# A change to a kernel

A Trainium2 kernel in raw Bass. Each change is traced through the code before it is run; then its result is given, and at the end why.

## The inputs

From the reference program:

~~~python
D_MODEL = 1024
BATCH = 1
SEQ = 1024
DEPTH = 1
CHUNK = 64
D_MIX = D_MODEL
D_MLSTM = D_MIX // 2
D_POOL = D_MIX - D_MLSTM
N_MLSTM_HEADS = 4
HEAD_DIM = D_MLSTM // N_MLSTM_HEADS
POOL_WINDOWS = (2, 4, 8, 16)
N_POOL_GROUPS = len(POOL_WINDOWS)
POOL_GROUP_DIM = D_POOL // N_POOL_GROUPS
CONV_WIDTH = 4
D_FF = 4 * D_MODEL
OFF_Q = 0
OFF_K = OFF_Q + D_MLSTM
OFF_V = OFF_K + D_MLSTM
OFF_G = OFF_V + D_MLSTM
OFF_O = OFF_G + 2 * N_MLSTM_HEADS
OFF_P = OFF_O + D_MLSTM
D_IN = OFF_P + D_POOL
ALPHA = (2.0 * DEPTH) ** 0.25
BETA = (8.0 * DEPTH) ** -0.25
LN_EPS = 1e-5
_first_inputs = first_inputs
_narrow_inputs = first_inputs
N_META = 16
Q_BLOCK = 128
D_CONV = 512
CONV_WIDTH_2 = 31
N_HEADS = 8
QK_NOPE = 64
QK_ROPE = 32
V_HEAD = 64
D_ATTN = N_HEADS * V_HEAD
Q_LORA = 384
KV_LORA = 256
ROPE_THETA = 10000.0
D_MIX_2 = D_CONV + D_ATTN
D_IN_2 = 2 * D_CONV + Q_LORA + KV_LORA + QK_ROPE
D_FF_2 = 2816
FFN_CONV_WIDTH = 3
EPS = 1e-6
NEG = -1e30
D_MIX_3 = 2 * D_MODEL
def setup_inputs(seed=0):
    out = dict(first_inputs(seed))
    for name, value in second_inputs(seed + 1).items():
        if name != "x":
            out[name + "_2"] = value
    for name, value in third_inputs(seed + 2).items():
        if name != "x":
            out[name + "_3"] = value
    return out
def setup_inputs(seed=0):
    import zlib
    import numpy as np
    out = dict(_drawn_inputs(seed))
    spreads = {}
    factors = {}
    for name, (base, spread) in spreads.items():
        noise = np.random.default_rng([zlib.crc32(name.encode()), seed]).standard_normal(out[name].shape)
        drawn = base * np.exp(spread * noise) if base else spread * noise
        out[name] = __import__('jax').numpy.asarray(drawn.astype(out[name].dtype))
    for name, factor in factors.items():
        out[name] = (out[name] * factor).astype(out[name].dtype)
    return out
~~~

## The kernel

This version passes the check below. Parts that the changes do not touch are left out, as marked.

~~~python
from contextlib import ExitStack
import numpy as np
import concourse.bass as bass
from concourse import mybir
P = 128
S = 1024
D = 1024
DC = D // P
META = 16
WIDE = 1044
F32, F32R = mybir.dt.float32, mybir.dt.float32r
ACT, ALU, AX = mybir.ActivationFunctionType, mybir.AluOpType, mybir.AxisListType
# ... lines 13 to 16 left out
THREE = [(0, 348), (348, 348), (696, 348)]
# ... lines 18 to 21 left out
H2, QK, NOPE, ROPE = 8, 96, 64, 32
# ... lines 23 to 49 left out
class Lane:
    def __init__(self, e, own):
        self.e, self.own, self.tail, self.seen = e, own, None, {}
    def wait_ge(self, stream, value):
        if self.seen.get(stream.name, 0) < value:
            self.seen[stream.name] = value
            self.e.wait_ge(stream.sem, stream.base + value)
    def settle(self):
        if self.tail is not None:
            self.wait_ge(*self.tail)
# ... lines 60 to 68 left out
    def tt(self, out, a, b, op, inc=None):
        self.mark(self.e.tensor_tensor(out, a, b, op), inc)
    def ts(self, out, a, s1, s2, op0, op1, inc=None):
# ... lines 72 to 75 left out
    def stt(self, out, a, s, b, op0, op1, inc=None):
        self.mark(self.e.scalar_tensor_tensor(out, a, s, b, op0, op1), inc)
    def scan(self, out, a, b, first, op0, op1, inc=None):
        self.mark(self.e.tensor_tensor_scan(out, a, b, first, op0, op1), inc)
    def reduce(self, out, a, op, inc=None, negate=False):
        self.mark(self.e.tensor_reduce(out, a, AX.X, op, negate=negate), inc)
    def reciprocal(self, out, a, inc=None):
        self.mark(self.e.reciprocal(out, a), inc)
    def dcopy(self, out, a, inc=None):
        self.mark(self.e.tensor_copy(out, a), inc)
    def memset(self, out, value, inc=None):
        self.mark(self.e.memset(out, value), inc)
    def act(self, out, a, func, bias=0.0, scale=1.0, accum=None, inc=None):
        if accum is None:
            self.mark(self.e.activation(out, a, func, bias=bias, scale=scale), inc)
        else:
            self.mark(self.e.activation(out, a, func, bias=bias, scale=scale, accum_out=accum), inc)
    def copy(self, out, a, inc=None):
        self.mark(self.e.copy(out, a), inc)
    def mm(self, products, inc, transpose=False):
        for out, lhsT, rhs, start, stop in products:
            if transpose:
                ins = self.e.transpose(out, lhsT, rhs)
            else:
                ins = self.e.matmul(out, lhsT, rhs, start=start, stop=stop, skip_group_check=True)
        self.mark(ins, inc)
# ... lines 102 to 104 left out
def advance(steps, n):
    for _ in range(n):
        if next(steps, None) is None:
            return
def drain(steps):
    for _ in steps:
        pass
# ... lines 112 to 117 left out
class Core:
    def __init__(self, nc, ctx, dram):
        self.nc, self.ctx, self.dram, self.streams, self.totals = nc, ctx, dram, {}, {}
# ... lines 121 to 130 left out
        self.products, self.finished, self.at = {}, [], {}
# ... lines 132 to 135 left out
        self.res = sb("res", [P, DC, WIDE])
# ... lines 137 to 142 left out
        self.ps = ctx.enter_context(nc.psum_tensor("psum", [P, 8, 512], F32))
# ... lines 144 to 154 left out
    def sbuf(self, name, shape, dt=F32, ctx=None):
        return (ctx or self.ctx).enter_context(self.nc.sbuf_tensor(name, shape, dt))
# ... lines 157 to 165 left out
        before = []
# ... lines 167 to 175 left out
        self.products[key] = p
        return p, before
    def view(self, p, rows=slice(0, P)):
        return self.ps[rows, p.first:p.first + p.width, 0:p.cols]
    def product(self, t, key, chunks, hi, lo, pieces, ready, parts=1):
        p, before = self.claim(key, len(pieces), pieces[0][1], parts)
# ... lines 182 to 185 left out
        for i, (t0, m) in enumerate(pieces):
            for k in range(len(chunks)):
# ... lines 188 to 198 left out
                last = i == len(pieces) - 1
# ... lines 200 to 211 left out
        before = []
# ... lines 213 to 219 left out
        self.products[key] = p
# ... lines 221 to 273 left out
    def label(self, name):
        self.at[name] = (self.tiles_done, len(self.finished))
# ... lines 276 to 305 left out
        a.act(out, out, ACT.Exp, scale=-0.5, inc=inc)
    def root_newton(self, v, out, scratch, sums, n, eps, inc=None, sums_taken=None):
# ... lines 308 to 313 left out
        v.tt(out, out, scratch, ALU.mult, inc=inc)
# ... lines 315 to 342 left out
        v.tt(x, x, mean, ALU.subtract, inc=self.centred)
# ... lines 344 to 350 left out
        v.stt(x, x, self.k.column(gain, k), root, ALU.mult, ALU.mult, inc=self.scaled)
# ... lines 352 to 354 left out
        v.ts(x, x, self.k.column(shift, k), None, ALU.add, None, inc=self.scaled)
class Mixer1:
# ... lines 357 to 377 left out
        self.q_in, self.k_in, self.q_t, self.k_t = T[3], T[4], T[5], T[6]
        self.v_f, self.v_t, self.m_bc, self.floor, self.prob = T[7], T[8], T[9], T[10], T[11]
# ... lines 380 to 382 left out
        self.size_f, self.softplus, self.rows = s("gate_size"), s("gate_softplus"), s("gate_rows")
# ... lines 384 to 387 left out
        self.score, self.shifted, self.exped = s("scores"), s("weights_shifted"), s("weights_exp")
        self.weighted, self.summed = s("scores_weighted"), s("values_summed")
        self.w_total, self.w_summed = s("weights_total"), s("weights_summed")
        self.size_den, self.copied, self.h_half = s("denominator_size"), s("values_copied"), s("h_half")
# ... lines 392 to 411 left out
        k, products = self.k, []
# ... lines 413 to 447 left out
    def pe_attend(self, t, h, fill):
        k, ps = self.k, self.k.ps
# ... lines 450 to 459 left out
        def scores(i):
            half, j, t0, w = self.BLOCKS_OF[i]
            if i < 2:
                t.wait_ge(self.silu, 2 * h + 1)
                t.wait_ge(self.k_ready, h + 1)
                t.wait_ge(self.spread_out, 4 * h + 3 + i)
            else:
                t.wait_ge(self.weighted, 12 * h + i - 1)
            t.mm([(ps[:, 4 + i % 2, 0:w], self.k_t[:, j * P:(j + 1) * P], self.q_t[:, t0:t0 + w], True, True)], self.score)
# ... lines 469 to 475 left out
        for i, (half, j, t0, w) in enumerate(self.BLOCKS_OF):
# ... lines 477 to 480 left out
            first, last = i in (0, 4), i in (3, 11)
# ... lines 482 to 485 left out
            if first:
                t.wait_ge(self.mixed, h)
                t.wait_ge(self.copied, 2 * h + half)
# ... lines 489 to 501 left out
    def pe(self, t):
        k, ps = self.k, self.k.ps
        self.pe_first(t)
        k.label("gates")
        drain(self.head_products(t, 0))
# ... lines 507 to 512 left out
        for h in range(H1):
            fill = self.head_products(t, h + 1) if h + 1 < H1 else self.pool_products(t)
            self.pe_attend(t, h, fill)
            drain(fill)
# ... lines 517 to 530 left out
    def act_products(self, a, name):
        k = self.k
        for p in k.since(self.act_at, name):
            n, h = p.key[0], p.key[-1]
            k.cast(a, p.tiles)
            if n == "gates":
                continue
            a.wait_ge(*p.done)
            if n in "qk":
                a.wait_ge(self.conv, 2 * h)
                a.copy(halves_of((self.q_in if n == "q" else self.k_in)[:, 3:3 + S]), k.view(p), inc=p)
            elif n == "v":
                a.wait_ge(self.v_turned, 2 * h)
                a.copy(halves_of(self.v_f[:, 0:S]), k.view(p), inc=p)
            elif n == "o":
                a.wait_ge(self.mixed, h - 1)
                a.act(halves_of(self.o_sig[h % 2][:, 0:S]), k.view(p), ACT.Sigmoid, inc=p)
            elif n == "pool":
                a.copy(halves_of(self.mix[:, 4 + h, 0:S]), k.view(p), inc=p)
        k.cast(a, k.at[name][0])
# ... lines 551 to 557 left out
    def act_attend(self, a, h):
        k, ps = self.k, self.k.ps
# ... lines 560 to 568 left out
        def exp(i):
            pr = self.prob[:, (i % 2) * 512:(i % 2) * 512 + self.BLOCKS_OF[i][3]]
            a.wait_ge(self.shifted, 12 * h + i + 1)
# ... lines 572 to 606 left out
        a.act(e_row, e_row, ACT.Exp, scale=-1.0)
# ... lines 608 to 661 left out
    def dve_quotient(self, v, h, half):
# ... lines 663 to 672 left out
        v.wait_ge(self.copied, 2 * h + half + 1)
        v.tt(self.hbuf[:, sl], self.m_bc[:, sl], self.floor[:, sl], ALU.mult, inc=self.h_half)
        yield True
    def dve_attend(self, v, h):
        k, ps = self.k, self.k.ps
# ... lines 678 to 705 left out
        drain(first_half)
        drain(self.dve_quotient(v, h, 1))
# ... lines 708 to 719 left out
        k, ps, work = self.k, self.k.ps, self.work
# ... lines 721 to 749 left out
        v.tt(B, i_row, A, ALU.subtract, inc=self.rows)
        v.settle()
        v.scan(M, one_row, B, 0.0, ALU.mult, ALU.max, inc=self.rows)
        v.settle()
        v.tt(AM, A, M, ALU.add, inc=self.rows)
# ... lines 755 to 771 left out
class Ffn1:
# ... lines 773 to 801 left out
    def sp(self, d):
# ... lines 803 to 810 left out
        for i in range(2):
# ... lines 812 to 814 left out
            c0, c1 = (0, META + 512) if i == 0 else (META + 512, WIDE)
# ... lines 816 to 819 left out
        k, m_ready, products = self.k, self.mixer.m_ready, []
# ... lines 821 to 868 left out
    def pe(self, t):
# ... lines 870 to 872 left out
        drain(self.pe_out(t, 0, 3))
        k.label("out1")
        fill = self.pe_out(t, 1)
        self.pe_norm(t, 0, self.squares, fill, self.NORM1[0], "1")
        drain(fill)
# ... lines 878 to 881 left out
        fill = rows(0)
        self.pe_norm(t, 1, self.squares, fill, self.NORM1[1], "1")
        drain(fill)
        k.label(("apply 1", 1))
        drain(rows(1))
        k.label(("group", 0))
        for g in range(FF1 // 4 - 1):
            for j in range(4 * g + (4 if g == 0 else 2), 4 * g + 6):
                drain(self.pe_hidden(t, j, None))
            drain(self.pe_project(t, g))
            k.label(("group", g + 1))
        for j in range(FF1 - 2, FF1):
            drain(self.pe_hidden(t, j, None))
        k.label("norm 2")
        drain(self.pe_project(t, 7, 0))
# ... lines 897 to 901 left out
        fill = self.pe_project(t, 7, 1)
# ... lines 903 to 911 left out
        for c in range(5):
            advance(fill, self.NORM2[3])
            if c == 4:
                drain(fill)
# ... lines 916 to 928 left out
    def act_products(self, a, name):
        k = self.k
        for p in k.since(self.act_at, name):
            if p.key[0] != "ff1":
                k.cast(a, p.tiles)
                continue
            _, j, half = p.key
            e = self.event[j, half]
            r = self.tmp[:, j % 2, :] if half is None else self.tmp[:, j % 2, 512 * half:512 * half + 512]
            h = self.h_hi[:, j % 6, :] if half is None else self.h_hi[:, j % 6, 512 * half:512 * half + 512]
            k.cast(a, p.tiles)
            a.wait_ge(*p.done)
            a.wait_ge(self.h_ready, e - 1)
            a.act(halves_of(r) if half is None else r, k.view(p) if half is None else k.ps[:, p.first, 0:512], ACT.Relu, inc=p)
            a.wait_ge(self.h_squared, e + 1)
            if j >= 6:
                group = next(g for g in range(8) if j - 6 in self.rows_of(g))
                a.wait_ge(*k.products["ff2", group, 7, None].done)
            a.copy(h, r, inc=self.h_rounded)
        k.cast(a, k.at[name][0])
# ... lines 949 to 1015 left out
    def dve_products(self, v, name):
        k = self.k
        for p in k.since(self.dve_at, name):
            if p.key[0] == "out1":
                _, i, m = p.key
# ... lines 1021 to 1026 left out
            elif p.key[0] == "ff1":
                _, j, half = p.key
# ... lines 1029 to 1035 left out
            else:
                _, g, m, half = p.key
# ... lines 1038 to 1069 left out
    def dve(self, v):
# ... lines 1071 to 1104 left out
        self.dve_products(v, ("sum 2", 0))
        self.dve_products(v, ("mean 2", 0))
        for c in range(8):
            self.norm.dve_centre(v, 2, c, row(0, c), self.mean2)
            self.dve_products(v, ("square 2", 0, c))
# ... lines 1110 to 1112 left out
        for c in range(5):
            scale_2(0, c + 1)
            split_2(0, c)
            self.dve_products(v, ("apply 2", 0, c))
# ... lines 1117 to 1131 left out
PIECES2 = [(0, 400, (0, 1, 2, 3)), (400, 384, (4, 5, 6)), (784, 256, (7, 8))]
CHUNKS2 = [(h, p, b) for h in range(H2) for p, (_, _, tiles) in enumerate(PIECES2) for b in range(tiles[-1] + 1)]
A_HEAD = len(CHUNKS2) // H2
class Mixer2:
    TAPS = dict(gate=[(0, 0), (1, 5), (1, 5), (1, 5)], a=(5, 5, 5, 0), row=(4, 5, 4, 5, 5), rot=2, kv=1, q=2)
    ROUND_AT = 8
    SCORE_AT = {10: 3, 11: 8, 12: 2, 13: 7, 14: 1, 15: 6, 16: 4, 17: 5}
# ... lines 1139 to 1141 left out
    def __init__(self, core, ffn):
        self.k, self.ffn, s = core, ffn, core.s
        self.total = ffn.total2
        with ffn.kept, ExitStack() as ctx:
            self.mix = core.sbuf("mix_2", [P, 8, WIDE], ctx=ctx)
            self.u_pad = core.sbuf("u_padded", [P, 4, CONV2 - 1 + WIDE], ctx=ctx)
            work = core.sbuf("work_2", [P, 3, WIDE], ctx=ctx)
# ... lines 1149 to 1161 stand in the diff
        plain = core.x_plain
        self.keys = [plain[:, 1, 5, :], plain[:, 1, 6, :], plain[:, 1, 7, :]]
        self.q_t = [work[:, WIDE * i:WIDE * i + WIDE] for i in range(2)]
        self.keys_r, self.q_r = [core.x_hi[:, 5 + i, :] for i in range(2)], core.x_hi[:, 7, :]
        self.A = [self.u_pad[:, c, 0:WIDE] for c in range(4)]
# ... lines 1167 to 1170 left out
        self.heads_set = s("heads_buffers_set")
        self.q_rounded = s("queries_rounded")
        self.scored, self.shifted, self.inverted = s("scores_2"), s("softmax_shift"), s("softmax_inverse")
        self.filled, self.copied = s("ring_bank_filled"), s("ring_bank_copied")
        self.weighed, self.o_copied, self.o_out = s("values_weighed"), s("head_copied"), s("head_out")
# ... lines 1176 to 1180 left out
    def sp(self, d):
# ... lines 1182 to 1186 left out
        d.wait_ge(self.weighed, len(CHUNKS2))
        d.wait_ge(self.o_out, 3 * H2)
        for i in range(4):
            d.dma(k.res[:, 2 * i:2 * i + 2, :], dram["spill_2"][:, 2 * i:2 * i + 2, :], self.h0_back[i])
    def early_taps(self):
        return sum(sum(x) if isinstance(x, tuple) else x for x in (*self.TAPS["gate"], self.TAPS["a"], self.TAPS["row"], self.TAPS["rot"],
# ... lines 1193 to 1196 left out
    def pe_branch(self, t):
        k = self.k
        for _ in range(CONV2 * 4 + 2):
            yield True
        for n, summed in enumerate((1, 8, 13)):
            t.wait_ge(self.u_step_v, summed)
            self.u_ring.append([])
            for t0, m in THREE:
                r, bank = self.pe_ring(t)
                t.mm([(k.ps[:, bank, 0:m], k.ones[:, :], self.A[0][:, t0:t0 + m], True, True)], self.filled)
# ... lines 1207 to 1210 left out
    def act_sums(self, a, n, out, scale):
        for r, (t0, m) in zip(self.u_ring[n], THREE):
            a.wait_ge(self.filled, r + 1)
# ... lines 1214 to 1216 left out
        for _ in range(CONV2 * 4 + 2):
# ... lines 1218 to 1292 left out
    def act_u_row(self, a, c):
        a.wait_ge(*self.k.products["q2", 7, 2].done)
        a.wait_ge(*self.k.products["keys", 3, 2].done)
# ... lines 1296 to 1302 left out
        p, before = k.claim(key, 3, 348)
# ... lines 1304 to 1307 left out
    def pe_in(self, t, key, cols):
        drain(self.k.product(t, key, [block_of("w_in_2", c, cols) for c in range(8)], self.k.hi, self.k.lo, THREE,
# ... lines 1310 to 1314 left out
    def pe_first(self, t):
        k, x2_ready, products = self.k, self.ffn.x2_ready, []
        for name, col in (("gate", 512), ("a", 0)):
# ... lines 1318 to 1323 left out
            products.append((p, tile))
        def step(p, tile, i, c):
            t.wait_ge(k.w_ready, 4 * tile + c // 2 + 1)
            t0, m = THREE[i]
# ... lines 1328 to 1343 left out
    def pe_ring(self, t, freed=None):
# ... lines 1345 to 1347 left out
        if freed is None:
            self.copies += 1
            freed = (self.copied, self.copies)
        self.ring_freed.append(freed)
        return r, 3 + r % 3
    def pe_values(self, t):
        k = self.k
        yield from k.moving_product(t, "v2", [("w_ukv_2", c * P, P, [(0, 2 * j * P + 64, 64), (64, (2 * j + 1) * P + 64, 64)])
                                              for c in range(2) for j in range(4)],
                                    [k.x_hi[:, 3 + c, :] for c in range(2)], [k.x_lo[:, 3 + c, :] for c in range(2)],
                                    [0] + [META + n * P for n in range(8)], lambda c: (self.p_ready, c + 1))
    def pe_keys(self, t, j, bank=None):
        k = self.k
        yield from k.product_by_piece(t, ("keys", j), [("w_ukv_2", c * P, P, [(0, 2 * j * P, 64), (64, (2 * j + 1) * P, 64)]) for c in range(2)],
                                      lambda c: k.x_hi[:, 3 + c, :], lambda c: k.x_lo[:, 3 + c, :], THREE, lambda c: [(self.p_ready, c + 1)],
                                      1, bank)
    def pe_queries(self, t, h, bank=None):
        k, c = self.k, h * QK
        yield from k.product_by_piece(t, ("q2", h), [("w_uq_2", b * P, P, [(0, c, 64), (64, c + 64, 32), (96, c + 80, 16), (112, c + 64, 16)])
                                                     for b in range(3)], k.hi, k.lo, THREE, lambda b: [(self.p_ready, 3 + b)], 2, bank)
# ... lines 1368 to 1375 stand in the diff
        return META if i in (4, 8) else 0
    def scores(self, i):
        b, nk = (0 if i > 4 else 2), META + i * P - self.first_col(i)
        return self.k.ps[:, b:b + -(-nk // 512), :].rearrange("p a b -> p (a b)")[:, 0:nk]
    def small_scores(self):
        return self.k.ps[:, 2, 144:144 + 16 * len(self.SMALL)]
    def pe_score(self, t, h, i):
        n, q0 = self.items, self.first_key(i)
        self.items += 1
# ... lines 1385 to 1391 stand in the diff
        if n >= 2:
            t.wait_ge(self.shifted, n - 1)
# ... lines 1394 to 1401 stand in the diff
                         for x, j in enumerate(self.SMALL)]
        t.mm(products, self.scored)
    def pe_row(self, t, h, p):
        r, bank = self.pe_ring(t)
        self.rows[h, p] = r
        t.wait_ge(self.shifted, 8 * h + (8 if p else 5))
        products, c = [], 0
        for i in PIECES2[p][2]:
            w = P if i else META
            column = self.neg_max[:, h % 2, i:i + 1] if i else self.neg_max[:, h % 2, 9:10]
            products.append((self.k.ps[0:1, bank, c:c + w], column, self.ident_r[:, 0:w], True, True))
            c += w
        t.mm(products, self.filled)
    def chunk(self, c):
        h, p, b = CHUNKS2[c]
        t0, m, tiles = PIECES2[p]
        q0 = max(t0, self.first_key(b))
        return slice(0, P if b else META), q0, t0 + m - q0
    def pe_chunk(self, t, c):
        h, p, b = CHUNKS2[c]
        rows, q0, m = self.chunk(c)
        r, bank = self.pe_ring(t)
# ... lines 1424 to 1434 stand in the diff
        c0 = q0 - PIECES2[p][0]
# ... lines 1436 to 1442 stand in the diff
        return 3 * CHUNKS2[c][0] + CHUNKS2[c][1]
    def columns(self, u):
        m = PIECES2[u % 3][1]
        return [(x, min(P, m - x * P)) for x in range(-(-m // P))]
    def pe_column(self, t, u):
        r, bank = self.pe_ring(t, (self.inverted, u + 1))
        self.sums_ring.append(r)
        t.wait_ge(self.o_copied, u + 1)
        raw = self.o_raw[u % 2]
        t.mm([(self.k.ps[0:w, bank, x:x + 1], raw[64:65, x * P:x * P + w], self.k.ident[64:65, 64:65], True, True)
              for x, w in self.columns(u)], self.filled, transpose=True)
    def pe_spread(self, t, u):
        r, bank = self.pe_ring(t, (self.o_out, u + 1))
        self.spread_ring.append(r)
        t.wait_ge(self.inverted, u + 1)
        t.mm([(self.k.ps[0:64, bank, x * P:x * P + w], self.inverse[0:w, u % 2, x:x + 1].broadcast_to([w, 64]), self.k.ident[0:w, 0:w], True, True)
              for x, w in self.columns(u)], self.filled, transpose=True)
    def pe(self, t):
        k = self.k
        self.ring_freed, self.copies, self.items, self.u_ring = [], 0, 0, []
        self.rows, self.chunk_ring, self.sums_ring, self.spread_ring = {}, [], [], []
# ... lines 1464 to 1474 left out
        for c in (2, 3):
            self.pe_gate(t, c)
        advance(branch, self.early_taps())
        k.label("latents")
        drain(self.pe_values(t))
# ... lines 1480 to 1498 stand in the diff
            if h + 1 < H2 and s in self.ROW_AT:
                for p in self.ROW_AT[s]:
                    self.pe_row(t, h + 1, p)
            advance(branch, self.taps(c))
            if self.ended(c - 2) is not None:
                self.pe_column(t, self.ended(c - 2))
            if self.ended(c - 4) is not None:
# ... lines 1506 to 1511 left out
        t.wait_ge(self.shifted, 8 * H2)
        for freed in self.ring_freed[-3:]:
            t.wait_ge(*freed)
        for n, first in (("uo", 0), ("oo", 4)):
            for m in range(8):
                drain(k.product(t, (n, m), [block_of("w_out_2", first + c, m * P) for c in range(4)],
                                lambda c: k.x_hi[:, first + c, :], lambda c: k.x_lo[:, first + c, :], THREE,
# ... lines 1519 to 1527 left out
    def rms_parts(self):
        return [(lambda x: halves_of(x[:, META:META + S]), self.k.ps[:, 6:8, :]), (lambda x: x[:, 0:META], self.total[:, 0:META])]
    def act_gate(self, a, c):
        p = self.k.products["gate", c]
        self.k.cast(a, p.tiles)
        if c == 0:
# ... lines 1534 to 1541 left out
            a.act(self.rms[:, 0:META + S], self.rms[:, 0:META + S], ACT.Exp, scale=-0.5, inc=self.rms_guess)
# ... lines 1543 to 1545 left out
        a.act(self.sig, self.sig, ACT.Sigmoid, inc=self.gate_sig)
        self.k.cast(a, self.k.products["a", c].tiles)
    def act_squares(self, a, rows):
        k = self.k
        for n, i in enumerate(rows):
# ... lines 1551 to 1557 left out
    def act_products(self, a, name):
        k = self.k
        for p in k.since(self.act_at, name):
            kind, n, i = p.key if len(p.key) == 3 else (*p.key, None)
            k.cast(a, p.tiles)
            a.wait_ge(*p.done)
            cols = None if i is None else slice(THREE[i][0], THREE[i][0] + THREE[i][1])
            bank = k.ps[:, p.first, :]
            if kind == "v2":
                rows = slice(0, P if n else META)
                a.wait_ge(self.p_ready, 2)
                a.copy(self.v_t[rows, n, :, 0:64], bank[rows, :].rearrange("p (h c) -> p h c", h=H2), inc=p)
            elif kind == "keys":
                if n:
                    a.wait_ge(self.filled, self.last_chunk(2 * n - 2))
                    a.wait_ge(self.scored, 16 * n)
                for x in range(2):
                    rows = bank[64 * x:64 * x + 64, 0:p.cols]
                    a.act(self.keys[(2 * n + x) % 3][0:64, cols], rows, ACT.Copy, scale=QK ** -0.5)
                    a.act(self.keys_r[x][0:64, cols], rows, ACT.Copy, scale=QK ** -0.5, inc=p if x else None)
            else:
                if n >= 2:
                    a.wait_ge(self.filled, self.last_chunk(n - 2))
                a.copy(self.q_t[n % 2][0:64, cols], bank[0:64, 0:p.cols], inc=p)
        k.cast(a, k.at[name][0])
    def last_chunk(self, h):
        return self.chunk_ring[A_HEAD * h + A_HEAD - 1] + 1
    def act_round(self, a, h):
# ... lines 1586 to 1588 left out
        a.copy(self.q_r[0:QK, 0:META + S], self.q_t[h % 2][0:QK, 0:META + S], inc=self.q_rounded)
    def act_row(self, a, h, p):
        r, (t0, m, _) = self.rows[h, p], PIECES2[p]
        a.wait_ge(self.filled, r + 1)
        a.copy(self.q_t[h % 2][QK:QK + 1, t0:t0 + m], self.k.ps[0:1, 3 + r % 3, 0:m], inc=self.copied)
    def act_exp(self, a, c):
# ... lines 1595 to 1601 stand in the diff
        a.wait_ge(self.weighed, c + 1)
        a.wait_ge(self.o_out, u - 1)
        a.copy(self.o_raw[u % 2][0:65, 0:m], self.k.ps[0:65, 6, 0:m], inc=self.o_copied)
    def act_o_row(self, a, c):
        k, A = self.k, self.A
        a.wait_ge(self.o_out, 6 * (c + 1))
# ... lines 1608 to 1610 left out
        a.wait_ge(self.filled, self.last_chunk(H2 - 1))
        a.wait_ge(*k.products["keys", 3, 2].done)
        a.act(k.x_hi[:, 4 + c, :], self.M[4 + c], ACT.Copy, scale=k.column("attn_out_g_2", c), inc=self.m_rounded)
    def act(self, a):
# ... lines 1615 to 1625 left out
            self.act_gate(a, c)
        advance(branch, self.early_taps())
        a.wait_ge(*k.products["a", 3].done)
        for n, i in enumerate((3, 4, 0, 1, 2)):
            a.wait_ge(self.part, n + 1)
            a.copy(k.x_hi[:, i, :], self.T[i], inc=self.p_rounded)
# ... lines 1632 to 1637 stand in the diff
        self.act_exp(a, 1)
        for c in range(len(CHUNKS2)):
            h, s = divmod(c, A_HEAD)
            if c + 2 < len(CHUNKS2):
                self.act_exp(a, c + 2)
            self.act_products(a, ("fill", c))
# ... lines 1644 to 1649 left out
            if self.ended(c) is not None:
# ... lines 1651 to 1654 left out
        drain(branch)
# ... lines 1656 to 1661 left out
        for m in range(8):
# ... lines 1663 to 1665 left out
            a.act(self.T[9] if m else self.T[8], k.res[:, m, :], ACT.Square, inc=self.h_square)
# ... lines 1667 to 1670 left out
    def act_out_row(self, a, m):
        k = self.k
        a.wait_ge(*k.products["uo" if m < 4 else "oo", 7].done)
        a.act(k.x_hi[:, m, :], k.res[:, m, :], ACT.Copy, scale=k.column("ffn_norm_g_2", m), inc=self.n_rounded)
# ... lines 1675 to 1721 left out
        v.tt(thirds_of(self.T[i]), k.view(p), thirds_of(self.rms), ALU.mult, inc=p)
# ... lines 1723 to 1726 left out
    def dve_normed(self, v, key, rows, nth, name):
        self.dve_root(v, key, self.T[11], self.sig, nth, len(rows) * P)
        for n, i in enumerate(rows):
            v.stt(self.T[i], self.T[i], self.k.column(name, n), self.T[11], ALU.mult, ALU.mult, inc=self.part)
    def dve_rotate_keys(self, v):
# ... lines 1732 to 1741 left out
        v.stt(out[64:96, :], out[64:96, :], QK ** -0.5, self.rms[64:96, :], ALU.mult, ALU.mult)
    def dve_products(self, v, name):
        k = self.k
        for p in k.since(self.dve_at, name):
            if p.key[0] == "q2":
                _, h, i = p.key
                cols = slice(THREE[i][0], THREE[i][0] + THREE[i][1])
                parts = self.rot_parts
                v.wait_ge(*p.done)
                if h >= 2:
                    v.wait_ge(self.filled, self.last_chunk(h - 2))
                v.settle()
                v.tt(parts[64:128, :], k.ps[64:128, p.first, 0:p.cols], self.rope_t[64:128, cols], ALU.mult)
                v.settle()
                v.tt(self.q_t[h % 2][64:96, cols], parts[64:96, :], parts[96:128, :], ALU.add, inc=p)
    def dve_heads(self, v):
        v.settle()
        for keys in self.keys:
            v.dcopy(keys[64:96, :], self.k_rot[64:96, :], inc=self.heads_set)
            v.memset(keys[96:97, :], 1.0, inc=self.heads_set)
        for keys in self.keys_r:
# ... lines 1763 to 1773 stand in the diff
        to = self.neg_max[:, h % 2, :]
# ... lines 1775 to 1785 stand in the diff
        r = self.sums_ring[u]
        v.wait_ge(self.filled, r + 1)
        if u >= 2:
            v.wait_ge(self.filled, self.spread_ring[u - 2] + 1)
        whole = [x for x, w in self.columns(u) if w == P]
# ... lines 1791 to 1794 left out
    def dve_head_out(self, v, u):
        r, (t0, m, _), h = self.spread_ring[u], PIECES2[u % 3], u // 3
        rows = slice(64 * (h % 2), 64 * (h % 2) + 64)
        v.wait_ge(self.filled, r + 1)
# ... lines 1799 to 1808 left out
    def dve_out_row(self, v, m):
        k = self.k
        v.wait_ge(self.n_rounded, m + 1)
        v.stt(k.x_lo[:, m, :], k.res[:, m, :], k.column("ffn_norm_g_2", m), k.x_hi[:, m, :].bitcast(F32), ALU.mult, ALU.subtract,
              inc=self.n_ready)
    def dve(self, v):
# ... lines 1815 to 1820 left out
        for n, i in enumerate((3, 4)):
# ... lines 1822 to 1827 left out
        for n, i in enumerate((0, 1, 2)):
# ... lines 1829 to 1834 left out
            advance(branch, self.TAPS["a"][c])
        for n, i in enumerate((3, 4, 0, 1, 2)):
            v.wait_ge(self.p_rounded, n + 1)
            v.tt(k.x_lo[:, i, :], self.T[i], k.x_hi[:, i, :].bitcast(F32), ALU.subtract, inc=self.p_ready)
        self.dve_heads(v)
        self.dve_at = [k.at["latents"][1]]
# ... lines 1841 to 1846 stand in the diff
            self.dve_products(v, ("fill", c))
            if h + 1 < H2 and s in self.SCORE_AT:
                self.dve_max(v, item)
                item += 1
            advance(branch, self.taps(c))
            if self.ended(c - 2) is not None:
                self.dve_inverse(v, self.ended(c - 2))
            if self.ended(c - 4) is not None:
# ... lines 1855 to 1859 left out
        drain(branch)
        for c in range(4):
            self.dve_o_row(v, c)
        for m in range(8):
            p, x = k.products["uo", m], k.res[:, m, :]
# ... lines 1865 to 1868 left out
        for m in range(8):
            p, x = k.products["oo", m], k.res[:, m, :]
# ... lines 1871 to 1883 left out
class Ffn2:
    RING = 5
    def __init__(self, core, mixer):
        self.k, self.mixer, s = core, mixer, core.s
        with ExitStack() as ctx:
            self.h_hi = core.sbuf("h2_hi", [P, self.RING, S], F32R, ctx=ctx)
            self.h_lo = core.sbuf("h2_lo", [P, self.RING, S], F32R, ctx=ctx)
# ... lines 1891 to 1906 left out
    def pe(self, t):
        k = self.k
        for g, (js, ks) in enumerate(self.groups):
            for j in js:
                for i in range(2):
                    drain(k.product(t, ("up", j, i), [block_of("w_ffn_up_2", c, i * FF2 * P + j * P) for c in range(8)], k.hi, k.lo, FFN2,
                                    lambda c, _: [(self.mixer.n_ready, c + 1)]))
            last = g == len(self.groups) - 1
            if last:
                self.pe_first_two(t, g, ks)
            for m in range(2 if last else 0, 8):
                drain(k.product(t, ("down", g, m), [block_of("w_ffn_down_2", c, m * P) for c in ks],
# ... lines 1919 to 1925 left out
        k, products = self.k, []
# ... lines 1927 to 1943 left out
    def act(self, a):
        k = self.k
        a.wait_ge(self.mixer.n_ready, 8)
        a.wait_ge(self.mixer.rms_sum, 4)
        k.root_guess(a, thirds_of(self.rms[:, :]), k.view(k.products["h rms",]), D, EPS, self.guess)
        for g, (js, ks) in enumerate(self.groups):
            last = g == len(self.groups) - 1
            for j in js:
                for i in range(2):
                    k.cast(a, k.products["up", j, i].tiles)
                a.wait_ge(self.convolved, j + 1)
                a.act(self.conv[:, 0, :], self.conv[:, 0, :], ACT.Silu, inc=self.silu)
                a.wait_ge(self.gated, j + 1)
                if j >= self.RING:
                    a.wait_ge(*k.products["down", self.group_of[j - self.RING], 7].done)
                a.copy(self.h_hi[:, j % self.RING, :], self.conv[:, 0, :], inc=self.h_rounded)
            for m in range(8):
                k.cast(a, k.products["down", g, m].tiles)
                if last:
                    x = k.real(m)
                    a.wait_ge(self.h_ready, FF2)
                    a.wait_ge(*k.products["down", g, m].freed)
                    a.wait_ge(self.total, 2 * (m - 1))
                    a.act(self.up[:, 0, 0:S] if m else self.conv[:, 0, :], x, ACT.Square, inc=self.square)
                    a.act(self.up[:, 1, 0:S] if m else self.conv[:, 1, :], x, ACT.Square, scale=k.column("final_norm_g_2", m), inc=self.square)
                    a.wait_ge(*k.products["up", FF2 - 1, 1].done)
                    a.act(k.x_hi[:, m, 0:S], x, ACT.Copy, scale=self.gains[:, m:m + 1], inc=self.x3_rounded)
    def dve(self, v):
# ... lines 1972 to 1978 left out
        for g, (js, ks) in enumerate(self.groups):
            last = g == len(self.groups) - 1
# ... lines 1981 to 2018 left out
class Mixer3:
# ... lines 2020 to 2086 left out
    def pe_next_head(self, t, h):
        if h < H3:
            yield from self.pe_in(t, ("q3", h), OFF3["q"] + h * P)
            yield from self.pe_in(t, ("k3", h), OFF3["k"] + h * P)
            yield from self.pe_in(t, ("bv", 2 * h), OFF3["bv"] + 2 * h * P)
    def pe_turn(self, t, src, nth):
        ps = self.k.ps
# ... lines 2094 to 2097 left out
    def pe_sgu(self, t):
        k, ps = self.k, self.k.ps
        for g in range(8):
            drain(self.pe_in(t, ("v3", g), OFF3["v"] + g * P))
        k.label("v3")
        fill = self.pe_first_gates(t)
# ... lines 2104 to 2114 left out
        drain(fill)
        k.label("v3 normed")
        fill = iter(())
        for g in range(8):
# ... lines 2119 to 2130 left out
            drain(fill)
# ... lines 2132 to 2134 left out
        ps, n, rows = self.k.ps, c // 2, slice(64 * (c % 2), 64 * (c % 2) + 64)
# ... lines 2136 to 2150 left out
    def pe_gla(self, t):
        k, ps = self.k, self.k.ps
        drain(self.pe_next_head(t, 0))
        k.label(("next", 0))
        for h in range(H3):
# ... lines 2156 to 2166 left out
            drain(fill)
# ... lines 2168 to 2204 left out
            if h == 3:
# ... lines 2206 to 2208 left out
                drain(fill)
# ... lines 2210 to 2215 left out
            drain(fill)
# ... lines 2217 to 2224 left out
    def act_products(self, a, name):
        k = self.k
        for p in k.since(self.act_at, name):
            k.cast(a, p.tiles)
            n, i = p.key[0], p.key[-1]
            if n in ("v3", "u3", "s3", "bg"):
                out, func = {"v3": (self.M[i % 8], ACT.Gelu), "u3": (self.u_g[i % 2], ACT.Gelu), "s3": (self.s_g[i % 2], ACT.Silu),
                             "bg": (self.g[i % 2], ACT.Silu)}[n]
                a.wait_ge(*p.freed)
                a.act(out, out, func, inc=self.active)
                self.activated[p.key] = self.active.count
        k.cast(a, k.at[name][0])
# ... lines 2237 to 2241 left out
        k, ps = self.k, self.k.ps
# ... lines 2243 to 2266 left out
        k, ps = self.k, self.k.ps
# ... lines 2268 to 2339 left out
    def act(self, a):
        k, ps = self.k, self.k.ps
        self.act_at, self.activated = [k.at["ffn 2"][1]], {}
        k.cast(a, k.at["ffn 2"][0])
        a.wait_ge(self.ffn.moments, 2)
        k.root_guess(a, halves_of(self.rms), ps[:, 4:6, :], D, EPS, self.guess)
        a.wait_ge(self.scale_ready, 1)
        k.root_guess(a, self.rms2, self.tmp, D, EPS, self.guess)
        self.act_sgu(a)
        self.act_gla(a)
    def dve_products(self, v, name):
# ... lines 2351 to 2390 left out
        k, ps = self.k, self.k.ps
# ... lines 2392 to 2426 left out
        ps = self.k.ps
# ... lines 2428 to 2442 left out
    def dve_gla(self, v):
        k, ps = self.k, self.k.ps
# ... lines 2445 to 2451 left out
        for h in range(H3):
# ... lines 2453 to 2495 left out
            if h == 3:
                drain(steps)
# ... lines 2498 to 2515 left out
        drain(self.dve_half_root(v, 1))
# ... lines 2517 to 2553 left out
        k, ps = self.k, self.k.ps
# ... lines 2555 to 2569 left out
class Out3:
    A_ROWS = [2, 3, 4, 0, 1, 5, 6, 7]
    ROWS = [0, 1, 2, 3, 4, 5, 10, 11, 6, 7, 12, 8, 9, 13, 14, 15]
    def __init__(self, core, mixer, out):
        self.k, self.mixer, self.out, s = core, mixer, out, core.s
        with ExitStack() as ctx:
# ... lines 2576 to 2579 left out
            last = core.sbuf("last_scratch", [P, 2, 512], ctx=ctx)
# ... lines 2581 to 2585 left out
        self.copied, self.square, self.added, self.summed = s("y_copied"), s("y_square"), s("y_total"), s("y_summed")
# ... lines 2587 to 2636 left out
        k, products = self.k, []
# ... lines 2638 to 2661 left out
    def pe(self, t):
        k = self.k
        k.label("mix 3")
        drain(self.pe_half(t, 0))
        k.label("half 3")
        self.pe_sum(t, 0)
        fill = self.pe_half(t, 1)
# ... lines 2669 to 2673 left out
        drain(fill)
        k.label("end")
        self.pe_sum(t, 1)
    def act_products(self, a, name):
        k = self.k
        for p in k.since(self.act_at, name):
            _, i, m = p.key
            n = 8 * i + m
            k.cast(a, p.tiles)
            x = k.res[:, m, 512 * i:512 * i + 512]
            a.wait_ge(*p.done)
            a.wait_ge(self.a_ready, 8)
            a.wait_ge(self.mixer.b_out, 10)
            a.copy(x, k.ps[:, p.first, 0:512], inc=p)
            a.settle()
            a.wait_ge(self.summed, i)
            a.wait_ge(self.added, 7 * i + m - 1)
            a.act(self.sq if m else self.total, x, ACT.Square, inc=self.square)
        k.cast(a, k.at[name][0])
# ... lines 2693 to 2705 left out
    def act(self, a):
        k = self.k
        self.act_at = [k.at["last sum"][1]]
        k.cast(a, k.at["mix 3"][0])
        self.act_products(a, "half 3")
        a.wait_ge(self.summed, 1)
        k.root_guess(a, self.root(0)[0], k.ps[:, 6, :], D, EPS, self.guess)
        self.act_products(a, "rest 3")
        for c in range(8):
            self.act_products(a, ("post", c))
        self.act_products(a, "end")
        a.wait_ge(self.summed, 2)
        k.root_guess(a, self.root(1)[0], k.ps[:, 7, :], D, EPS, self.guess)
    def dve_products(self, v, name):
        k = self.k
        for p in k.since(self.dve_at, name):
            _, i, m = p.key
            v.wait_ge(self.square, 8 * i + m + 1)
            if m:
                v.settle()
                v.tt(self.total, self.total, self.sq, ALU.add, inc=self.added)
# ... lines 2727 to 2748 left out
def build(nc, dram, out):
    ctx = ExitStack()
    with ctx:
        core = Core(nc, ctx, dram)
# ... lines 2753 to 2760 left out
        with nc.Block() as block:
            @block.tensor
            def _(e):
# ... lines 2764 to 2767 left out
            def _(e):
# ... lines 2769 to 2772 left out
            def _(e):
# ... lines 2774 to 2777 left out
            def _(e):
                core.pool(Lane(e, None))
            @block.sync
            def _(e):
# ... lines 2782 to 2789 left out
    for i, (name, row, rows, cols) in enumerate(blocks):
        src = inputs[name][0]
        for to, start, n in cols:
# ... lines 2793 to 2837 left out
~~~

## The check

Each version is built for the chip and then run in the instruction-level simulator with its race detector on. The run must end, and the outputs must be finite and agree with the reference within bounds. A version can fail by a data race, a semaphore race, a deadlock, NaN or inf, wrong values, a read of memory that it has not written, or a refusal by the build. The simulator fills memory that was never written with NaN and refuses most reads of bytes that still belong to an earlier tile. The race detector takes semaphore waits and drains, with what follows from them, as order. Queue order serves between TensorE's matmuls and transposes, except in the row-tile case below; on another engine it does not order a compute instruction's write after an earlier compute instruction's read, whatever the distance. It also counts as data races, when nothing orders them, two engines on one PSUM bank and 32-partition quadrant, reads included; two matmuls from different row tiles of one tiling mode into one bank and quadrant; and two Pool instructions in which different Q7 cores both read or both write the same 16 partitions, the cores being counted from each operand's start partition. A wait on an engine's compute instruction covers its earlier compute instructions. Most reads of SBUF or PSUM bytes last written under another tensor's name are refused, padding included.

## Change 1, to the kernel above

~~~diff
--- before.py
+++ after.py
@@ -1149,13 +1149,14 @@
             self.neg_max = core.sbuf("softmax_shift_columns", [P, 2, 12], F32R, ctx=ctx)
             self.ident_r = core.sbuf("identity_rounded", [P, P], F32R, ctx=ctx)
             self.inverse = core.sbuf("softmax_inverse_columns", [P, 2, 4], ctx=ctx)
-            self.mask = core.sbuf("chunk_mask", [1, 2 * P], F32R, ctx=ctx)
+            self.own_max = core.sbuf("own_chunk_shift", [P, 9], ctx=ctx)
         self.M = [self.mix[:, i, :] for i in range(8)]
         self.T = T = [core.res[:, i, :] for i in range(8)] + [work[:, i, :] for i in range(3)] + [self.total[:, :]]
         self.rms, self.comp_total, self.sig = T[8], T[9], T[10]
         self.k_rot, self.rope_t = self.M[6], self.M[7]
         res, work = core.res[:, :, :].rearrange("p a b -> p (a b)"), work[:, :, :].rearrange("p a b -> p (a b)")
         self.probs = [res[:, 400 * i:400 * i + 400] for i in range(4)]
+        self.diagonal_probs = [res[:, 2400 + 400 * i:2800 + 400 * i] for i in range(3)]
         self.o_raw = [res[:, 1600 + 400 * i:2000 + 400 * i] for i in range(2)]
         self.v_t = res[:, 3672:8352].rearrange("p (n h c) -> p n h c", n=9, h=H2)
         self.rot_parts = work[:, 2688:3036]
@@ -1368,8 +1369,18 @@
     def pe_next_head(self, t, h):
         if h < H2:
             if h % 2 == 0:
-                yield from self.pe_keys(t, h // 2, 7)
-            yield from self.pe_queries(t, h, 7)
+                keys = self.pe_keys(t, h // 2, 7)
+                for _ in THREE:
+                    advance(keys, 2)
+                    yield True
+                drain(keys)
+            queries = self.pe_queries(t, h, 7)
+            for _ in THREE:
+                advance(queries, 2)
+                yield True
+                advance(queries, 1)
+                yield True
+            drain(queries)
     def first_key(self, i):
         return META + (i - 1) * P if i else 0
     def first_col(self, i):
@@ -1385,7 +1396,7 @@
         if n == 0:
             for m in range(9):
                 t.wait_ge(*self.k.products["v2", m].freed)
-            t.wait_ge(self.heads_set, 12)
+            t.wait_ge(self.heads_set, 13)
         for m in range(3):
             t.wait_ge(*self.k.products["keys", h // 2, m].freed)
         t.wait_ge(self.q_rounded, h + 1)
@@ -1394,8 +1405,7 @@
         out, q, keys, k0 = self.scores(i), self.q_r, self.keys_r[h % 2], self.first_col(i)
         nk = META + i * P - k0
         edges = sorted({0, nk} | {e for e in (512,) if e < nk})
-        products = [(out[:, c:e], q[0:QK, q0:q0 + P], keys[0:QK, k0 + c:k0 + e], True, e < nk) for c, e in zip(edges, edges[1:])]
-        products.append((out[:, nk - 64:nk], self.mask[0:1, 0:P], self.mask[0:1, P + 64:2 * P], False, True))
+        products = [(out[:, c:e], q[0:QK, q0:q0 + P], keys[0:QK, k0 + c:k0 + e], True, True) for c, e in zip(edges, edges[1:])]
         if i == 1:
             small = self.small_scores()
             products += [(small[:, 16 * x:16 * x + 16], q[0:QK, self.first_key(j):self.first_key(j) + P], keys[0:QK, 0:META], True, True)
@@ -1424,11 +1434,13 @@
         self.chunk_ring.append(r)
         t.wait_ge(*self.ring_freed[self.rows[h, p]])
         k0, out = self.first_key(b), self.k.ps[rows, bank, 0:m]
-        diagonal = b > 0 and b in PIECES2[p][2]
-        products = [(out, self.keys[h % 3][0:QK + 1, k0:k0 + rows.stop], self.q_t[h % 2][0:QK + 1, q0:q0 + m], True, not diagonal)]
-        if diagonal:
-            products.append((out[:, 0:P], self.mask[0:1, P:2 * P], self.mask[0:1, 0:P], False, True))
-        t.mm(products, self.filled)
+        t.mm([(out, self.keys[h % 3][0:QK + 1, k0:k0 + rows.stop], self.q_t[h % 2][0:QK + 1, q0:q0 + m], True, True)], self.filled)
+    def diagonal(self, c):
+        b = lambda x: CHUNKS2[x][2] > 0 and CHUNKS2[x][2] in PIECES2[CHUNKS2[x][1]][2]
+        return sum(b(x) for x in range(c)) if b(c) else None
+    def probs_of(self, c):
+        n = self.diagonal(c)
+        return self.probs[c % 4] if n is None else self.diagonal_probs[n % 3]
     def pe_weigh(self, t, c):
         h, p, b = CHUNKS2[c]
         rows, q0, m = self.chunk(c)
@@ -1436,7 +1448,7 @@
         t.wait_ge(*self.ring_freed[self.chunk_ring[c]])
         if b == 0:
             t.wait_ge(self.o_copied, 3 * h + p)
-        t.mm([(self.k.ps[0:65, 6, c0:c0 + m], self.v_t[rows, b, h, :], self.probs[c % 4][rows, 0:m], b == 0, b == PIECES2[p][2][-1])], self.weighed)
+        t.mm([(self.k.ps[0:65, 6, c0:c0 + m], self.v_t[rows, b, h, :], self.probs_of(c)[rows, 0:m], b == 0, b == PIECES2[p][2][-1])], self.weighed)
     def ended(self, c):
         if c < 0 or CHUNKS2[c][2] != PIECES2[CHUNKS2[c][1]][2][-1]:
             return None
@@ -1480,19 +1492,22 @@
         drain(self.pe_keys(t, 0))
         drain(self.pe_queries(t, 0))
         k.label("heads")
-        for i in self.SCORE_AT.values():
+        fill = self.pe_next_head(t, 1)
+        for n, i in enumerate(self.SCORE_AT.values()):
             self.pe_score(t, 0, i)
+            advance(fill, 1)
+            k.label(("tile", n))
         for p in range(3):
             self.pe_row(t, 0, p)
         self.pe_chunk(t, 0)
         self.pe_chunk(t, 1)
         for c in range(len(CHUNKS2)):
             h, s = divmod(c, A_HEAD)
-            if s == 0:
+            if s == 0 and h:
                 fill = self.pe_next_head(t, h + 1)
             if c + 2 < len(CHUNKS2):
                 self.pe_chunk(t, c + 2)
-            advance(fill, 2)
+            advance(fill, 1)
             k.label(("fill", c))
             if h + 1 < H2 and s in self.SCORE_AT:
                 self.pe_score(t, h + 1, self.SCORE_AT[s])
@@ -1595,7 +1610,12 @@
         r, (rows, _, m) = self.chunk_ring[c], self.chunk(c)
         a.wait_ge(self.filled, r + 1)
         a.wait_ge(self.weighed, c - 3)
-        a.act(self.probs[c % 4][rows, 0:m], self.k.ps[rows, 3 + r % 3, 0:m], ACT.Exp, inc=self.copied)
+        probs, scores = self.probs_of(c), self.k.ps[:, 3 + r % 3, :]
+        if self.diagonal(c) is None:
+            a.act(probs[rows, 0:m], scores[rows, 0:m], ACT.Exp, inc=self.copied)
+        else:
+            a.act(probs[0:64, 0:64], scores[0:64, 0:64], ACT.Exp)
+            a.act(probs[:, 64:m], scores[:, 64:m], ACT.Exp, inc=self.copied)
     def act_head_copy(self, a, c):
         u = self.ended(c)
         m = PIECES2[u % 3][1]
@@ -1632,6 +1652,8 @@
         self.act_at = [k.at["latents"][1]]
         self.act_products(a, "heads")
         self.act_round(a, 0)
+        for n in range(8):
+            self.act_products(a, ("tile", n))
         for p in range(3):
             self.act_row(a, 0, p)
         self.act_exp(a, 0)
@@ -1763,11 +1785,8 @@
             v.dcopy(keys[64:96, :], self.k_rot[64:96, :], inc=self.heads_set)
         v.dcopy(self.ident_r[:, :], self.k.ident[:, :], inc=self.heads_set)
         v.memset(self.v_t[:, :, :, 64:65], 1.0, inc=self.heads_set)
-        mask = self.mask[0:1, :].bitcast(F32)
-        v.memset(mask, 0.0)
-        v.settle()
-        v.memset(mask[:, 0:64], -1e30, inc=self.heads_set)
-        v.memset(mask[:, P + 64:2 * P], 1.0, inc=self.heads_set)
+        for probs in self.diagonal_probs:
+            v.memset(probs[64:P, 0:64], 0.0, inc=self.heads_set)
         v.memset(self.mix[:, 4:8, META + S:WIDE], 0.0)
     def dve_max(self, v, n):
         h, i = n // 8, list(self.SCORE_AT.values())[n % 8]
@@ -1775,11 +1794,17 @@
         if h >= 2:
             v.wait_ge(self.filled, self.rows[h - 2, 2] + 1)
         v.wait_ge(self.scored, n + 1)
-        last = n % 8 == 7
-        v.reduce(to[:, i:i + 1], self.scores(i), ALU.max, inc=None if last or i == 1 else self.shifted, negate=True)
+        last, own = n % 8 == 7, self.own_max[64:P, :]
+        seen = META + i * P - self.first_col(i) - 64
+        v.reduce(to[:, i:i + 1], self.scores(i)[:, 0:seen], ALU.max, negate=True)
+        v.reduce(own[:, i:i + 1], self.scores(i)[64:P, seen:seen + 64], ALU.max, inc=None if last or i == 1 else self.shifted, negate=True)
         if i == 1:
-            v.reduce(to[:, 9:12], self.small_scores().rearrange("p (n k) -> p n k", n=3), ALU.max, inc=self.shifted, negate=True)
+            v.reduce(to[:, 9:12], self.small_scores().rearrange("p (n k) -> p n k", n=3), ALU.max, negate=True)
+            v.settle()
+            v.tt(to[64:P, 1:4], to[64:P, 1:4].bitcast(F32), own[:, 1:4], ALU.min, inc=self.shifted)
         if last:
+            v.settle()
+            v.tt(to[64:P, 4:9], to[64:P, 4:9].bitcast(F32), own[:, 4:9], ALU.min)
             v.settle()
             v.tt(to[:, 4:9:4], to[:, 4:9:4].bitcast(F32), to[:, 10:12].bitcast(F32), ALU.min, inc=self.shifted)
     def dve_inverse(self, v, u):
@@ -1841,6 +1866,7 @@
         self.dve_products(v, "heads")
         for n in range(len(self.SCORE_AT)):
             self.dve_max(v, n)
+            self.dve_products(v, ("tile", n))
         item = len(self.SCORE_AT)
         for c in range(len(CHUNKS2)):
             h, s = divmod(c, A_HEAD)
~~~

### Trace

1. Hunks in order.
 - `mask` ([1,256] F32R) goes and `own_max` ([P,9] F32) comes. `diagonal_probs` are three views of `res`, flat columns 2400..3600.
 - `pe_next_head` becomes a coarser generator.
 - The `heads_set` wait goes 12 to 13.
 - The mask product leaves `pe_score` (banks 0-1 or 2) and `pe_chunk` (banks 3-5).
 - `diagonal` and `probs_of` are new, and `pe_weigh` reads `probs_of(c)`.
 - `pe` starts head 1's fill inside the score loop with labels `("tile", n)`, and each fill advance drops to 1.
 - `act_exp` splits diagonal chunks in two. ACT and DVE follow the tile labels.
 - `dve_heads` zeroes three corners instead of building the mask.
 - `dve_max` reduces two key ranges and joins them through `own_max`.

2. Space and overlap. `own_max` needs 36 bytes per partition against 1024 before. The last diagonal view ends at 3600. `o_raw` ends at 2400 and `v_t` starts at 3672, so the three views overlap neither of them, nor `probs` (0..1600).

3. Are the old bytes T[2] and T[3] (columns 2088..4176) free at the memset? The loop before `dve_heads` waits `p_rounded` to 5 and then reads T[i] on DVE. `dve_heads` opens with `v.settle()`. ACT's and DVE's last printed reads are therefore ordered before the corner memsets.

4. `heads_set` count: 3 copies and 3 memsets for `keys` give 6, `keys_r` gives 8, `ident_r` 9, `v_t` 10, three corners 13. The wait asks for 13, so it is reachable and covers every corner.

5. Does the split reproduce the mask? The old product put -1e30 on key rows 64..127 against query columns 0..63. ACT now writes `probs[0:64, 0:64]` and `probs[:, 64:m]`, and the corner `[64:P, 0:64]` keeps 0.0. Diagonal m values are 384, 256, 128 in piece 0, the same in piece 1, and 256, 128 in piece 2. The first query is `first_key(b)` in each case (16 for b=1, 400 for b=4), so the corner is at column 0. `probs[rows, 0:m]` is fully written under the name `res`, and no exp touches the corner.

6. Is three buffers enough? Per head of 20 chunks the diagonals are s = 1,2,3,8,9,10,18,19. Reuse is three diagonals later: 1 to 8, 8 to 18, 10 to 21, 18 to 22, 19 to 23. The least distance is 4. `a.wait_ge(self.weighed, c - 3)` at c=22 asks for 19, which means chunk 18 is weighed. At c=23 it asks for 20, which covers chunk 19. The shortest case is just covered.

7. The first ACT half has no `inc`. The second carries `copied`, and a wait on it covers the earlier one. `pe_weigh` and the ring's next user both wait on that count, so the PSUM reads of both halves are closed too.

8. Scores without the mask product: for i=8, nk=1024 and edges 0, 512, 1024 give two products in two banks, each start and stop. For i=1, nk=144 and the small products start at column 144 of bank 2. A later start clears bits, not data, as the Trainium skill's PSUM page states. The scores stay intact.

9. `dve_max` ranges: `seen` is nk-64. At i=4, nk=512 and seen=448. At i=5, nk=656 and the own range is 592..656. Rows 0..63 lose exactly the keys that the mask hid. Rows 64..127 take the min of two negated maxima, which is the full negated maximum.

10. Are the joined columns ready? The order is 3,8,2,7,1,6,4,5. At i=1 (n%8=4) columns 1,2,3 of both tensors exist. At i=5 (last) columns 4..8 exist. `settle` precedes each join. `own` column 0 is never read. `pe_row` for piece 0 waits `8h + 5`, the increment of the i=1 join. The others wait for 8h+8.

11. `shifted` still rises once per item: the own reduce on plain items, the join at i=1, the final min on the last. `pe_score` n waits `shifted` n-1, so the bank used two items earlier has had both of its reductions finished.

12. Could `own_max` be overwritten under an earlier read, since DVE queue order does not protect that? Columns 1..3 are read at n%8=4, and the settles in the last item cover that instruction. Columns 4..8 are read just before the second settle. The next head's writes follow both. Both join inputs start at partition 64, the same quadrant, and only the reduces read PSUM, so the operands are legal.

13. Head 1's queries now run early in bank 7. The first `pe_score` has waited for `v2` freed, `keys` 0 freed and `q_rounded` 1. PE at n=0 does two chunks, at n=1 the third, and at n=2 piece 1 needs piece 0 freed. ACT reaches it in its tile loop. DVE reaches it after `dve_max(1)`, which needs `scored` 2, already issued. No cycle appears. The writes land in `q_t[1]`, formerly T[9], after `p.done`, which follows the `heads_set` wait on PE, so earlier DVE uses are done.

14. Does the slower fill finish in time? For an even next head: keys at s=0,1,2, queries piece 0 at 3,4, piece 1 at 5,6, piece 2 at 7,8, and the closing drain at s=9. `pe_score` of that head starts at s=10, so its products exist. `ROUND_AT = 8` is tighter. The last chunk of piece 2 is issued at s=8 before `k.label(("fill", c))`, and ACT takes that label's products before the left-out lines that would round. This holds if `product_by_piece` records the product no later than its last step; that code is left out. Odd heads end by s=5 and have room.

15. The waits for later keys (`scored` 16n, `last_chunk(2n-2)`) refer to score tiles and chunks all issued before s=0 of the current head. A slower fill only delays them.

16. Weighing: no printed line yields a fault. The riskiest new access is the reuse of `diagonal_probs` at distance 4, closed by `a.wait_ge(self.weighed, c - 3)`. The remaining exposure is the rounding at s=8 with no slack, where a late record would show as a hang or a race. The forecast is a pass.

Verdict before the run: it passes the check (chance of passing: 80 in 100).

### Result

The version failed with a data race.

~~~text
RaceCondition: Single-core race (core 0)
WRITE(mix_2) without proper synchronization with prior op READ(mix_2) which is DVE instruction #761, but this WRITE is only synchronized with DVE instructions through #753.
Prior Instruction I-22439 : DVE TensorCopy out=[dt.float32r@x_hi_set+540792:[[8352, 32], [1, 1044]]] in=[dt.float32@mix_2_set+540792:[[8352, 32], [1, 1044]]]  update:S[heads_buffers_set]++1
Current Instruction I-22445 : DVE Memset out=[dt.float32@mix_2_set+5216:[[8352, 128], [1044, 4], [1, 4]]] mode=Const constant=0  update:S[dve_steps]++1
~~~

## Trying a fix

The message puts the read in DVE #761, a copy of `k_rot` into float32r. Source offset 540792 is 64*8352 + 6*1044: partition 64 of `M[6]`, all 1044 columns; the same destination offset gives `x_hi` row 6, so it is the second `keys_r` copy. The write at 5216 = 4*1044 + 1040 is the memset of `mix` rows 4..7, columns 1040..1043. They share row 6's last four columns. The opening `v.settle()` covers only through #753; #754 to #761 are the eight key instructions. The change deleted, with the mask, the `v.settle()` before that memset. A repair can restore a wait after the copies. Directly before the memset, it also covers the `keys` copies; the other writes in `dve_heads` touch no bytes that it read since its opening settle.

~~~diff
--- before.py
+++ after.py
@@ -1788,4 +1788,5 @@
         for probs in self.diagonal_probs:
             v.memset(probs[64:P, 0:64], 0.0, inc=self.heads_set)
+        v.settle()
         v.memset(self.mix[:, 4:8, META + S:WIDE], 0.0)
     def dve_max(self, v, n):
~~~

The new settle waits for the last corner memset, and that wait covers all earlier DVE instructions, including the five reads of `k_rot`. It adds no increment, so `heads_set` still reaches 13, and it waits only on DVE's own finished work, so it adds no deadlock. The remaining risk is a second fault hidden so far: the early queries in bank 7, or the rounding at s=8 that rests on left-out lines. A pass is more likely than not. Chance of passing: 80 in 100.

The patched version passed the check.

The pass confirms that the restored `v.settle()` orders the reads of `k_rot` before the `mix` memset and that no further fault shows in the check; the patched version was not run on a chip. It is a real wait, so it cures the fault and keeps the whole change. It also waits for the `ident_r`, `v_t` and corner writes; a settle right after the `keys_r` loop would order the same reads without them.

## Why change 1 failed

The check's rule decides: outside TensorE, queue order does not order a compute instruction's write after an earlier compute instruction's read, whatever the distance. Before the change, the settle after `v.memset(mask, 0.0)` stood between the copies and the write to `mix`, and protected them in passing.

Chip (not run): likely only the checker objects. The contested bytes reach key columns 1040 to 1043, and no printed product reads keys past column 1039. The Trainium skill's VectorE page reports stale data for a VectorE read after a VectorE write with no wait, and says that one intervening VectorE instruction removes it. Here the order is a write after a read, and five VectorE instructions stand between the reported copy and the memset. That supports only an inference about the chip.

The trace in hindsight. Step 3 is true of the corner memsets but stops there. It used the opening `v.settle()` to order earlier work and never looked at what follows inside `dve_heads`. Step 1 listed the mask block as merely replaced, and step 4 counted the increments of the code that replaced it, yet neither recorded that a `v.settle()` left with it. The alias was printed: `self.k_rot, self.rope_t = self.M[6], self.M[7]`, with `self.M` being the mix rows.

Step 12 even stated that DVE queue order does not protect a write under an earlier read, but applied this to `own_max` only. Step 16's "no printed line yields a fault" is therefore false, and so is its forecast of a pass.

Steps 4 and 6 hold on recount: 13 for `heads_set`, and diagonal reuse at distance 4 or more. Step 14's worry about rounding at s=8 is not the fault reported here, and the patched version passed with that order unchanged.

To carry over. When a removed block contains a wait such as `settle`, take each access that still follows it on the same engine and resolve its aliases. Check each write against the earlier reads that no remaining wait covers, since outside TensorE this checker does not accept queue order for a compute instruction's write after an earlier compute instruction's read. Check also any access that relied on the removed wait for an earlier write.
